# A change to a kernel

A Trainium2 kernel in raw Bass. Each change is traced through the code before it is run; then its result is given, and at the end why.

## The inputs

From the reference program:

~~~python
D_MODEL = 1024
BATCH = 1
SEQ = 256
DEPTH = 2
HEAD_DIM = 64
DIFF_W = (D_MODEL * 3 // 8)
DELTA_W = (D_MODEL * 3 // 8)
CONV_CH = D_MODEL - DIFF_W - DELTA_W
DIFF_HEADS = DIFF_W // HEAD_DIM
DIFF_DIM = HEAD_DIM // 2
DELTA_HEADS = DELTA_W // HEAD_DIM
CONV_WIDTH = 31
SHORT_CONV = 3
CHUNK = 64
Q_BLOCK = 128
D_FF = 4 * D_MODEL
IN_W = 2 * CONV_CH + 3 * DIFF_W + 4 * DELTA_W + 4 * DELTA_HEADS
NORM_EPS = 1e-6
GRID_W = 64
CTX_LEN = 256
N_MIXERS = 2
N_MLA_LAYERS = (DEPTH + N_MIXERS - 1) // N_MIXERS
N_POOL_LAYERS = DEPTH // N_MIXERS
MLA_HEADS = 8
QK_NOPE_DIM = 128
QK_ROPE_DIM = 64
V_HEAD_DIM = 128
Q_LORA_RANK = 384
KV_LORA_RANK = 256
MLA_IN_DIM = Q_LORA_RANK + KV_LORA_RANK + QK_ROPE_DIM
ROPE_THETA = 10000.0
POOL_WINDOWS = (2, 4, 8, 16)
N_POOL_GROUPS = 4
POOL_GROUP_DIM = D_MODEL // N_POOL_GROUPS
PEER_HEADS = 8
PEER_N_KEYS = 128
PEER_N_EXPERTS = PEER_N_KEYS * PEER_N_KEYS
PEER_QUERY_DIM = 256
PEER_HALF = PEER_QUERY_DIM // 2
PEER_TOPK = 16
def setup_inputs(seed=0):
    out = dict(first_inputs(seed))
    for name, value in second_inputs(seed + 1).items():
        if name != "x":
            out[name + "_2"] = value
    return out
def setup_inputs(seed=0):
    import zlib
    import numpy as np
    out = dict(_drawn_inputs(seed))
    spreads = {}
    factors = {'conv_ln_b': 4.242,
     'ctx_2': 8.0,
     'c_ctx_2': 6.676,
     'b_mod_2': 3.368,
     'mla_w_in_2': 2.962,
     'mla_q_norm_2': 8.0,
     'mla_kv_norm_2': 8.0,
     'mla_w_uq_2': 5.65,
     'mla_w_ukv_2': 2.893,
     'mla_w_o_2': 2.788,
     'pool_scale_2': 5.185}
    for name, (base, spread) in spreads.items():
        noise = np.random.default_rng([zlib.crc32(name.encode()), seed]).standard_normal(out[name].shape)
        drawn = base * np.exp(spread * noise) if base else spread * noise
        out[name] = jnp.asarray(drawn.astype(out[name].dtype))
    for name, factor in factors.items():
        out[name] = (out[name] * factor).astype(out[name].dtype)
    return out
~~~

## The kernel

This version passes the check below. Parts that the changes do not touch are left out, as marked.

~~~python
from contextlib import ExitStack
import math
import numpy as np
import concourse.bass as bass
from concourse import mybir
F32 = mybir.dt.float32
F32R = mybir.dt.float32r
U32 = mybir.dt.uint32
BF16 = mybir.dt.bfloat16
ALU = mybir.AluOpType
ACT = mybir.ActivationFunctionType
AX = mybir.AxisListType
P = 128
S = 256
TB = S // P
D = 1024
KT = D // P
# ... lines 18 to 28 left out
RING = 4
SLOT = 2048
SPLIT = KT * S + 4 * D
BANK = 512
# ... lines 33 to 37 left out
PH, TOPK = 8, 16
HH = 2 * PH
WINDOWS = (2, 4, 8, 16)
ALPHA = (2.0 * DEPTH) ** 0.25
NEG = -3.4e38
# ... lines 43 to 51 stand in the diff
class Stream:
    def __init__(self):
        self.base, self.before, self.prior = {}, {}, {}
        g, loads, last = 0, [0] * RING, [None] * RING
        order = []
        for _ in range(DEPTH):
            order += [("mix", MIX_SLOTS), ("ff", FF_SLOTS)]
        peer = lambda l: [(f"qk{l}", QK_SLOTS), (f"early{l}", HALF_SLOTS), (f"exp{l}", EXP_SLOTS), (f"late{l}", HALF_SLOTS)]
# ... lines 60 to 62 left out
        for seg, n in order:
            rep = seen.get(seg, 0)
            seen[seg] = rep + 1
            if rep == 0:
                self.base[seg], self.before[seg] = g, list(loads)
# ... lines 68 to 76 left out
    def ring(self, seg, pos):
        return (pos + (seg[:5] == "early")) % RING
    def loaded(self, seg, pos, lay=None):
        r = self.ring(seg, pos)
        n = 16 * (self.before[seg][r] + pos // RING + 1)
        return n if lay is None else lay * (16 * self.per_layer[r]) + n
    def used(self, seg, pos, lay=None):
        n = self.base[seg] + pos + 1
        return n if lay is None else lay * LAYER_SLOTS + n
STREAM = Stream()
class Jobs:
    def __init__(self, jobs):
        self.n = len(jobs)
        self.at, self.who, self.nth = {}, [], []
        total = {"act": 0, "dve": 0}
        for i, (key, who) in enumerate(jobs):
            assert key not in self.at, key
            self.at[key] = i
# ... lines 95 to 103 left out
    def _at(self, it, per, n):
        return n if it is None else it * per + n
    def give(self, pe, key, it=None):
        i = self.at[key]
# ... lines 108 to 113 left out
    def take(self, eng, who, key, it=None):
        i = self.at[key]
        assert self.who[i] == who and self.nth[i] - 1 == self.next[who] % self.total[who], (key, who)
        self.next[who] += 1
        eng.wait_ge(self.filled, self._at(it, self.n, i + 1))
        return i % NBANK
    def evac(self, eng, key, it=None):
        i = self.at[key]
        w = self.who[i]
        eng.wait_ge(self.read[w], self._at(it, self.total[w], self.nth[i]))
    def peek(self, eng, key, it=None):
        i = self.at[key]
        eng.wait_ge(self.filled, self._at(it, self.n, i + 1))
# ... lines 127 to 164 left out
class Sig:
    def __init__(self, ctx, nc, name, per):
        self.sem, self.per, self.name = ctx.enter_context(nc.semaphore(name)), per, name
    def at(self, n=None, it=None):
# ... lines 169 to 171 left out
class Steps:
    def __init__(self, eng, sem, per, it=None):
        self.eng, self.sem, self.per, self.it, self.n = eng, sem, per, it, 0
# ... lines 175 to 177 left out
    def settle(self):
        self.eng.wait_ge(self.sem, self.n if self.it is None else self.it * self.per + self.n)
# ... lines 180 to 187 left out
    def take(self, *dims):
        n = math.prod(dims)
        v = self.t[:, self.off:self.off + n]
        self.off += n
        assert self.off <= self.t.shape[1], (self.off, self.t.shape)
        return shaped(v, *dims)
def shaped(v, *dims):
    if len(dims) == 1:
        return v
    names = "abcd"[:len(dims)]
    return v.rearrange(f"p ({' '.join(names)}) -> p {' '.join(names)}", **{k: d for k, d in zip(names[1:], dims[1:])})
# ... lines 199 to 257 left out
def plan_memory(nc, ctx, k):
    start = -(-nc.sbuf_base // 32) * 32
    ring = ctx.enter_context(nc.sbuf_tensor("ring", [P, RING * SLOT], F32))
    k.sb = ctx.enter_context(nc.sbuf_tensor("sb", [P, 53200 - RING * SLOT], F32))
    k.alias = lambda name, at, n: nc.alloc_sbuf_tensor_at(name, [P, n], F32R, offset=start + 4 * (RING * SLOT + at), align_bytes=4)
    k.psum = [ctx.enter_context(nc.psum_tensor(f"bank{i}", [P, BANK], F32)) for i in range(8)]
# ... lines 264 to 269 left out
    k.hT = a.take(KT, S)
    k.stat = a.take(16)
    k.zero = a.take(64).bitcast(BF16)
    k.zero_row = a.take(256).bitcast(BF16)
# ... lines 274 to 280 left out
    k.late = k.free - (C_POOL - C_LATE)
# ... lines 282 to 349 left out
class Release:
    def __init__(self, k):
        self.k, self.owed = k, 0
    def owe(self):
        self.owed += 1
    def pay(self, ins):
        if self.owed:
            ins.then_inc(self.k.weights_used, self.owed)
            self.owed = 0
def slot(k, pe, seg, pos, lay=None):
    r = STREAM.ring(seg, pos)
    pe.wait_ge(k.weights_loaded[r], STREAM.loaded(seg, pos, lay))
    return k.ring[r]
def pe_transpose_x(k, pe, J, key, src, lay, rel=None):
# ... lines 364 to 372 left out
def pe_layer(k, pe, lay):
    J, c, ps, rel = k.J1, k.c, k.psum, Release(k)
    wait = lambda sig, n=None: pe.wait_ge(sig.sem, sig.at(n, lay))
# ... lines 376 to 458 left out
    for name, base in (("kn", 3), ("vn", 6)):
# ... lines 460 to 534 left out
    for n in range(4):
# ... lines 536 to 542 left out
        for dr, (tb, par) in enumerate(where):
# ... lines 544 to 548 left out
            if n:
                for p in range(PAIRS):
                    m = pe.matmul(ps[b][rows, p * P:(p + 1) * P], k.nwT[:, dr, tb, p, rows], k.st[:, dr, p, :],
                                  start=False, stop=False, skip_group_check=True)
# ... lines 553 to 592 left out
    for s in range(4):
        w = slot(k, pe, "mix", 14 + s, lay)
        for kk in range(2):
            kt = 2 * s + kk
            for tb in range(TB):
                for half in range(2):
                    m = pe.matmul(ps[4 + 2 * tb + half][:, :], k.hT[:, kt, tb * P:(tb + 1) * P],
                                  w[:, kk * D + half * 512:kk * D + (half + 1) * 512], start=kt == 0, stop=kt == KT - 1)
# ... lines 601 to 603 left out
    rel.owe()
    wait(k.h_scaled, 4)
    pe_transpose_x(k, pe, J, "h2", k.xn, lay, rel)
    J.evac(pe, ("h2", 2), lay)
    J.evac(pe, ("h2", 3), lay)
    pe_experts(k, pe, FF_SLOTS, k.FF, lay, k.y_ff)
    pe.wait_ge(k.mod_added, lay * MOD_OPS + (MOD_OPS + MOD_CHUNKS + 1))
    b = J.give(pe, "mod", lay)
    for t in range(MOD_COLS):
        chunk, at = (t // 16, t % 16) if t < 48 else (MOD_CHUNKS, t - 48)
        m = pe.matmul(ps[b][:, t:t + 64], k.mod_sum[:, chunk, at * P:(at + 1) * P], c["ones"][:, 0:64], start=True, stop=True)
    m.then_inc(J.filled, 1)
    J.evac(pe, "mod", lay)
def pe_transpose_heads(k, pe, J, key, src, lay):
    for i in range(2):
        b = J.give(pe, (key, i), lay)
        for kk in range(2 if i == 0 else 1):
            for tb in range(TB):
# ... lines 622 to 628 stand in the diff
        pe.wait_ge(X.u_split, j)
        for kt in range(KT):
            hi, lo = X.uh[u % 2][:, kt * P:(kt + 1) * P], k.ring_r[u][:, kt * P:(kt + 1) * P]
            for i, (w, h) in enumerate(((hi, X.hh), (hi, k.hT_r), (lo, X.hh))):
                m = pe.matmul(ps[u][:, 0:S], w, h[:, kt, :], start=(kt, i) == (0, 0), stop=(kt, i) == (KT - 1, 2))
        m.then_inc(X.up, 1)
    def down(u, j):
        pe.wait_ge(X.v_split, j)
        pe.wait_ge(X.weighted, j)
        for tb in range(TB):
            t = slice(tb * P, (tb + 1) * P)
            for half in range(2):
                d = slice(half * 512, (half + 1) * 512)
                hi, lo = X.vh[u % 2][:, d], k.ring_r[u][:, D + half * 512:D + (half + 1) * 512]
                for g, w in ((X.gh[u % 2], hi), (X.gh[u % 2], lo), (X.gl[u % 2], hi)):
# ... lines 644 to 650 stand in the diff
        for u in range(4):
            up((u + 1) % 4, base + i * 4 + (u + 2))
            down(u, base + i * 4 + (u + 1))
    for u in range(4):
        if u < 3:
            up(u + 1, base + (n - 4 + u + 2))
        down(u, base + (n - 4 + u + 1))
    for t in range(0 if late is None else EARLY):
        r, half, j = t // 2 % RING, t % 2, late * EARLY + t + 1
        if t == EARLY - 1:
            before_last()
        pe.wait_ge(k.late_split, j)
        pe.wait_ge(k.late_weighted, j)
        for tb in range(TB):
            rows = slice(tb * P, (tb + 1) * P)
            for d in range(2):
                hi = X.late_vh[t % 4][:, d * 512:(d + 1) * 512]
                lo = k.ring_r[r][:, half * D + d * 512:half * D + (d + 1) * 512]
                for g, w in ((X.gh[t % 2], hi), (X.gh[t % 2], lo), (X.gl[t % 2], hi)):
                    m = pe.matmul(ps[4 + 2 * tb + d][:, :], g[:, rows], w, start=False, stop=False, skip_group_check=True)
        m.then_inc(k.weights_used if half else k.late_down, 1)
    pe.matmul(ps[7][:, 0:64], k.zero[:, :], k.zero_row[:, 0:64], start=False, stop=True,
              skip_group_check=True).then_inc(done.sem, 1)
def bc(v, *dims):
    return v.to_broadcast([P] + list(dims))
def dve_evac_h(k, v, J, key, col, lay):
    for i in (1, 3):
        b = J.take(v, "dve", (key, i), lay)
        for kk in range(2):
            kt = 2 * i + kk
            m = v.tensor_scalar(k.hT[:, kt, :], k.psum[b][:, kk * S:(kk + 1) * S], k.vec[:, col + kt:col + kt + 1], None, ALU.mult)
        m.then_inc(J.read["dve"], 1)
def dve_post(k, v, st, lay, which, done):
    v.wait_ge(k.y_rstd.sem, k.y_rstd.at(which + 1, lay))
    v.wait_ge(k.post_loaded, lay * 32 + 32)
    for tb in range(TB):
        for half in range(2):
            t = k.tmp512[half]
            st.link(v.scalar_tensor_tensor(t, k.psum[4 + 2 * tb + half][:, :], k.stat[:, 8 + tb:9 + tb],
# ... lines 690 to 694 left out
def dve_experts(k, v, seg, n, X, lay, factor, static=False, squared=False, aside=None):
    base, chain0 = X.base(lay), lay * (1 if squared else 2 * n + 1)
    def u_low(u, j):
        v.wait_ge(X.u_high, j)
        v.tensor_tensor(k.ring_r[u][:, 0:D], k.ring[u][:, 0:D], X.uh[u % 2].bitcast(F32), ALU.subtract).then_inc(X.u_split, 1)
    def v_low(u, j):
        v.wait_ge(X.v_high, j)
        v.tensor_tensor(k.ring_r[u][:, D:SLOT], k.ring[u][:, D:SLOT], X.vh[u % 2].bitcast(F32), ALU.subtract).then_inc(X.v_split, 1)
# ... lines 703 to 713 left out
    v.tensor_copy(X.hh, k.hT).then_inc(X.chain, 1)
    v.wait_ge(X.chain, chain0 + 1)
    v.tensor_tensor(k.hT_r, k.hT, X.hh.bitcast(F32), ALU.subtract).then_inc(X.h_split, 1)
    u_low(0, base + 1)
    v_low(0, base + 1)
    u_low(1, base + 2)
    def tile(i, u, last=False):
        j = base + i * 4 + (u + 1)
        weight(i, u, j, chain0 + i * 8 + (2 * u + 2))
        if not (last and u > 1):
            u_low((u + 2) % 4, base + i * 4 + (u + 3))
        if aside is not None:
            aside(i, u)
        if not (last and u == 3):
            v_low((u + 1) % 4, base + i * 4 + (u + 2))
    with v.Fori(0, n // 4 - 1) as i:
        for u in range(4):
# ... lines 731 to 736 stand in the diff
    elif t % 2:
        eng.wait_ge(k.weights_used, STREAM.used(f"late{l}", (t - 2) // 2))
    else:
        eng.wait_ge(k.late_down, l * HALF_SLOTS + (t - 2) // 2 + 1)
def dve_late(k, v, X, l):
    for t in range(EARLY):
        r, half, j = t // 2 % RING, t % 2, l * EARLY + t + 1
# ... lines 744 to 746 left out
        v.tensor_tensor(g, X.back[r][:, half * S:(half + 1) * S], k.W[:, :, EXP_SLOTS + t], ALU.mult).then_inc(k.late_g, 1)
        v.wait_ge(k.late_v_high, j)
        w = slice(half * D, (half + 1) * D)
# ... lines 750 to 752 left out
def act_late(k, a, X, l):
    def v_high(t):
        r, half = t // 2 % RING, t % 2
        if half == 0:
            a.wait_ge(k.weights_loaded[r], STREAM.loaded(f"late{l}", t // 2))
        if t < 2:
            a.wait_ge(X.up, X.base(l) + EXP_SLOTS)
        else:
            late_down(k, a, l, t - 2)
        a.activation(X.late_vh[t % 4], k.ring[r][:, half * D:(half + 1) * D], ACT.Copy).then_inc(k.late_v_high, 1)
    v_high(0)
    v_high(1)
    for t in range(EARLY):
        late_down(k, a, l, t)
        a.wait_ge(k.late_g, l * EARLY + t + 1)
        a.activation(X.gh[t % 2], X.late_g[t % 2], ACT.Copy).then_inc(k.late_g_high, 1)
        if t + 2 < EARLY:
            v_high(t + 2)
def dve_layer(k, v, lay):
    J, c, ps = k.J1, k.c, k.psum
    st = Steps(v, k.dve_step, DVE_STEPS, lay)
    wait = lambda sig, n=None: v.wait_ge(sig.sem, sig.at(n, lay))
# ... lines 775 to 973 left out
    def modulation(i, u):
        if u < MOD_CHUNKS:
            v.wait_ge(k.mod_loaded[u], i * 16 + lay * (16 * KT) + 16)
# ... lines 977 to 981 left out
    v.wait_ge(k.sums_zeroed.sem, k.sums_zeroed.at(1, lay))
# ... lines 983 to 987 left out
def act_squares_x(k, a, sa, lay, n0):
    for tb in range(TB):
        a.activation(k.junk, k.x[:, tb, :], ACT.Square, accum_out=k.stat[:, tb:tb + 1]).then_inc(k.h_squares.sem, 1)
        a.wait_ge(k.h_squares.sem, k.h_squares.at(n0 + tb + 1, lay))
# ... lines 992 to 998 left out
def act_y_squares(k, a, lay, n0):
    for i in range(4):
        a.activation(k.junk[:, 0:512], k.psum[4 + i][:, :], ACT.Square, accum_out=k.stat[:, 2 + i:3 + i]).then_inc(k.y_squares.sem, 1)
        a.wait_ge(k.y_squares.sem, k.y_squares.at(n0 + i + 1, lay))
def act_layer(k, a, lay):
    J, ps = k.J1, k.psum
    sa = Steps(a, k.act_step, ACT_STEPS, lay)
    wait = lambda sig, n=None: a.wait_ge(sig.sem, sig.at(n, lay))
    a.dma_start(k.vec[:, :], k.dram["vec1"][bass.ds(lay, 1)].rearrange("a p n -> (a p) n")).then_inc(k.params_loaded, 16)
    a.dma_start(k.row[:, :], k.dram["row1"][bass.ds(lay, 1), :].to_broadcast([P, RCOLS])).then_inc(k.params_loaded, 16)
# ... lines 1009 to 1014 left out
    for tb in range(TB):
        b = J.take(a, "act", ("zb", tb), lay)
        sa.done(a.activation(k.zs[:, tb, :], ps[b][:, 0:384], ACT.Silu))
        a.activation(k.ba[:, tb, :], ps[b][:, 384:408], ACT.Copy).then_inc(J.read["act"], 1)
# ... lines 1019 to 1084 left out
    for i in range(2):
        a.dma_start(k.post[i], k.dram["post1"][bass.ds(lay, 1), i * D:(i + 1) * D].to_broadcast([P, D])).then_inc(k.post_loaded, 16)
# ... lines 1087 to 1096 left out
    a.activation(k.hT[:, 0:2, :], k.cxc[:, :, :], ACT.Silu).then_inc(k.conv_out.sem, 1)
# ... lines 1098 to 1111 left out
def act_experts(k, a, seg, n, X, lay, func, static=False, squared=False):
    base = X.base(lay)
    slay = None if static else lay
    first = STREAM.used(seg, 0, slay)
    def u_high(u, more, j=None):
# ... lines 1117 to 1119 left out
        a.activation(X.uh[u % 2], k.ring[u][:, 0:D], ACT.Copy).then_inc(X.u_high, 1)
    def v_high(u, used=None):
        if used is not None:
            a.wait_ge(k.weights_used, used)
        a.activation(X.vh[u % 2], k.ring[u][:, D:SLOT], ACT.Copy).then_inc(X.v_high, 1)
# ... lines 1125 to 1127 left out
    def tile(i, u, last=False):
        j = base + i * 4 + (u + 1)
        a.wait_ge(X.up, j)
        a.activation(X.r[u % 2], k.psum[u][:, 0:S], func).then_inc(X.acted, 1)
        if squared:
# ... lines 1133 to 1135 left out
            a.activation(X.gh[u % 2], X.g[u % 2], ACT.Copy).then_inc(X.squared, 1)
# ... lines 1137 to 1150 left out
def pool_layer(k, p, lay):
    J, c = k.J1, k.c
    sp = Steps(p, k.pool_step, POOL_STEPS, lay)
    wait = lambda sig, n=None: p.wait_ge(sig.sem, sig.at(n, lay))
# ... lines 1155 to 1208 left out
def sp_layers(k, sp):
    w = k.dram["w1"]
    def load(r, g):
        sp.dma_start(k.ring[r], w[bass.ds(g, 1)].rearrange("a p n -> (a p) n")).then_inc(k.weights_loaded[r], 16)
    def used(pos, lay, seg="mix"):
        sp.wait_ge(k.weights_used, STREAM.used(seg, pos, lay))
    def mod_load(c, g):
        sp.dma_start(k.mod_in[c], k.dram["w_mod"][bass.ds(g, 1)].rearrange("a p n -> (a p) n")).then_inc(k.mod_loaded[c], 16)
    for pos in range(RING):
        load(pos, pos)
    with sp.Fori(0, DEPTH) as lay:
        base = lay * LAYER_SLOTS
        for pos in range(RING, MIX_SLOTS):
            used(pos - RING, lay)
            load(pos % RING, base + pos)
        for j in range(RING):
            used(STREAM.prior[("ff", 0, j)], lay)
            load(j, base + (MIX_SLOTS + j))
        sp.wait_ge(k.h_rstd.sem, k.h_rstd.at(2, lay))
        for c in range(MOD_CHUNKS):
            mod_load(c, lay * (KT * MOD_CHUNKS) + c)
        sp.dma_start(k.ctx[:, :, :], k.dram["ctx"].rearrange("(t p) d -> p t d", p=P)).then_inc(k.ctx_loaded, 16)
        with sp.Fori(0, FF_SLOTS // 4 - 1) as i:
            for u in range(4):
                sp.wait_ge(k.weights_used, STREAM.used("ff", u, lay) + i * 4)
                load(u, base + i * 4 + (MIX_SLOTS + 4 + u))
                if u < MOD_CHUNKS:
                    sp.wait_ge(k.mod_added, lay * MOD_OPS + i * (MOD_CHUNKS + 1) + (MOD_CHUNKS + 1 + u + 2))
                    mod_load(u, lay * (KT * MOD_CHUNKS) + i * MOD_CHUNKS + (MOD_CHUNKS + u))
        for j in range(RING):
            used(FF_SLOTS - RING + j, lay, "ff")
            load(j, base + (LAYER_SLOTS + j))
# ... lines 1241 to 1249 left out
W_GROUPS = S // 4
# ... lines 1251 to 1264 left out
    j += [(("o", MH - 1), "dve")]
    j += [(("g", i), "act") for i in range(2)]
    return j
def peer_jobs():
# ... lines 1269 to 1275 stand in the diff
def pool_jobs():
    j = [(("xt", i), both(i)) for i in range(4)]
    j += [(("z", i), "act") for i in range(4)]
    j += [(("gp", i), both(i)) for i in range(4)]
    j += [(("g", i), "act") for i in range(2)]
    return j
def plan_memory2(k):
    b = Arena(k.sb, k.free)
    k.hot = [shaped(b.take(1024), 2, 4, P)]
    k.rT = b.take(3, S)
    b.take(SPLIT - (b.off - k.late))
# ... lines 1287 to 1292 left out
    hot = b.take(1024)
    k.hot.append(shaped(hot, 2, 4, P))
    work = b.off
    k.W = b.take(S, P)
    m = Arena(k.sb, work)
    k.cmod = m.take(16)
    k.hc = m.take(KT, TOK)
# ... lines 1300 to 1303 left out
    k.kn, k.vv = m.take(MH, TOK), m.take(4, D)
# ... lines 1305 to 1308 left out
    k.oT = k.hT
    n = Arena(k.sb, m.off)
    k.gbc, k.lng, k.lnb, k.diag = n.take(D), n.take(D), n.take(D), n.take(8, P)
    k.ptmp = [k.diag.rearrange("p a b -> p (a b)")[:, i * 512:(i + 1) * 512] for i in range(2)]
    r = Arena(k.sb, work)
    k.qT = r.take(HH, S)
    k.s = r.take(TB, HH, NK)
    k.s2 = r.take(HH, NK)
    k.val, k.ixf = r.take(HH, TOPK), r.take(HH, TOPK)
    k.ix = r.take(HH, TOPK).bitcast(U32)
    k.cand, k.cand2, k.eq = (r.take(PH, TOPK * TOPK) for _ in range(3))
    k.top, k.posf, k.posa, k.posb = (r.take(PH, TOPK) for _ in range(4))
# ... lines 1321 to 1327 stand in the diff
    k.za = [q.take(2, LZ) for _ in range(2)]
    k.pooled = q.take(KT, S)
    k.LZ = LZ
    k.inv_count = q.take(len(WINDOWS), S)
def pe_transpose(k, pe, J, key, src, it=None):
    for i in range(4):
        b = J.give(pe, (key, i), it)
        for kk in range(2):
            for tb in range(TB):
                t = pe.transpose(k.psum[b][:, kk * S + tb * P:kk * S + (tb + 1) * P],
                                 src[:, tb, (2 * i + kk) * P:(2 * i + kk + 1) * P], k.c["ident"])
        t.then_inc(J.filled, 1)
def pe_row(k, pe, J, sig, it=None):
    pe.wait_ge(k.diag_ready.sem, sig)
    for i in range(2):
        b = J.give(pe, (("g", i)), it)
        pe.matmul(k.psum[b][:, :], k.c["ones"], k.diag[:, 4 * i:4 * i + 4, :], start=True, stop=True).then_inc(J.filled, 1)
def pe_out(k, pe, seg, pos0, src):
    for s in range(4):
        w = slot(k, pe, seg, pos0 + s)
        for kk in range(2):
            kt = 2 * s + kk
            for tb in range(TB):
                for half in range(2):
                    m = pe.matmul(k.psum[4 + 2 * tb + half][:, :], src[:, kt, tb * P:(tb + 1) * P],
                                  w[:, kk * D + half * 512:kk * D + (half + 1) * 512], start=kt == 0, stop=kt == KT - 1)
        m.then_inc(k.weights_used, 1)
    pe.matmul(k.psum[0][:, 0:64], k.zero[:, :], k.zero_row[:, 0:64], start=True, stop=True).then_inc(k.y2_acc.sem, 1)
def pe_mla(k, pe):
    J, c, ps = k.J2, k.c, k.psum
    pe.wait_ge(k.ctx_loaded, 16 * DEPTH)
    pe_transpose(k, pe, J, "ct", k.ctx)
    pe.wait_ge(k.x_done.sem, k.x_done.at(1, DEPTH - 1))
# ... lines 1361 to 1363 left out
    rel = Release(k)
    for t, key in enumerate([("zq", 0), ("zq", 1), ("zq", 2), ("zk", 0), ("zk", 1), "zr"]):
        w = slot(k, pe, "mla", t // 2)
        n = S if t < 3 else TOK
        b = J.give(pe, key)
        for kt in range(KT):
            m = pe.matmul(ps[b][:, 0:n], w[:, (t % 2) * D + kt * P:(t % 2) * D + (kt + 1) * P], k.hc[:, kt, 0:n],
                          start=kt == 0, stop=kt == KT - 1)
            if kt == 0:
                rel.pay(m)
        m.then_inc(J.filled, 1)
        if t % 2:
            rel.owe()
    pe.wait_ge(k.z_squares, 1)
    b = J.give(pe, "sq")
    for i in range(3):
        m = pe.matmul(ps[b][:, 0:S], c["ones"], k.zsq[:, i, :], start=i == 0, stop=i == 2)
        rel.pay(m) if i == 0 else None
# ... lines 1382 to 1391 left out
    for i in range(6):
        b = J.give(pe, ("uq", i))
        for kk in range(2):
            t = 2 * i + kk
            w = slot(k, pe, "mla", 3 + t // 5)
# ... lines 1397 to 1416 left out
        for kt in range(2):
# ... lines 1418 to 1421 left out
    for i in range(8):
        tok, half = i // 2, i % 2
        b = J.give(pe, ("uv", i))
        for kt in range(2):
            m = pe.matmul(ps[b][:, :], k.zkv[:, kt, tok * P:(tok + 1) * P], w[:, kt * D + half * 512:kt * D + (half + 1) * 512],
                          start=kt == 0, stop=kt == 1)
            rel.pay(m) if kt == 0 else None
        m.then_inc(J.filled, 1)
    rel.owe()
# ... lines 1431 to 1433 left out
    def score(n):
# ... lines 1435 to 1440 left out
        rel.pay(m)
# ... lines 1442 to 1465 left out
    pe_row(k, pe, J, 1)
    J.evac(pe, ("g", 1))
    pe_out(k, pe, "mla", 8, k.oT)
def pe_peer(k, pe, l):
    J, c, ps = k.J3, k.c, k.psum
# ... lines 1471 to 1475 left out
    rel = Release(k)
    for i in range(8):
        w = slot(k, pe, seg, i)
        b = J.give(pe, ("q", i), l)
        for kk in range(2):
            for kt in range(KT):
                m = pe.matmul(ps[b][:, kk * S:(kk + 1) * S], w[:, kk * D + kt * P:kk * D + (kt + 1) * P], k.hT[:, kt, :],
                              start=kt == 0, stop=kt == KT - 1)
                rel.pay(m) if kt == 0 else None
        m.then_inc(J.filled, 1)
        rel.owe()
    w = slot(k, pe, seg, 8)
    J.evac(pe, ("q", 6), l)
    J.evac(pe, ("q", 7), l)
    for i in range(8):
        tb, part = i // 4, i % 4
        b = J.give(pe, ("s", i), l)
        for a in range(4):
            hh = 4 * part + a
            m = pe.matmul(ps[b][:, a * P:(a + 1) * P], k.qT[:, hh, tb * P:(tb + 1) * P], w[:, hh * P:(hh + 1) * P], start=True, stop=True)
# ... lines 1496 to 1502 stand in the diff
            m = pe.matmul(ps[b][:, 0:S], w[:, (t % 2) * D + kt * P:(t % 2) * D + (kt + 1) * P], k.hT[:, kt, :],
                          start=kt == 0, stop=kt == KT - 1)
            rel.pay(m) if kt == 0 else None
        m.then_inc(J.filled, 1)
        if t % 2:
            rel.owe()
    for i, (arr, n) in enumerate(((0, 2), (2, 1))):
        if i == 0:
            pe.wait_ge(k.sel_ready.sem, k.sel_ready.at(2, l))
        b = J.give(pe, ("rt", i), l)
        for a in range(n):
            for tb in range(TB):
                m = pe.transpose(ps[b][:, a * S + tb * P:a * S + (tb + 1) * P],
                                 k.sel[:, tb, arr + a, :, :].rearrange("p h k -> p (h k)"), c["ident"])
                rel.pay(m)
# ... lines 1518 to 1537 stand in the diff
    pe_transpose(k, pe, J, "xt", k.x)
    J.evac(pe, ("xt", 2))
    J.evac(pe, ("xt", 3))
    rel = Release(k)
    for i in range(4):
        w = slot(k, pe, "pool", i)
        b = J.give(pe, ("z", i))
        for kk in range(2):
            for kt in range(KT):
                m = pe.matmul(ps[b][:, kk * S:(kk + 1) * S], w[:, kk * D + kt * P:kk * D + (kt + 1) * P], k.hT[:, kt, :],
                              start=kt == 0, stop=kt == KT - 1)
                rel.pay(m) if kt == 0 else None
        m.then_inc(J.filled, 1)
        rel.owe()
    w = slot(k, pe, "pool", 4)
    for g in range(4):
        pe.wait_ge(k.pooled_ready, g + 1)
        b = J.give(pe, ("gp", g))
        for dt in range(2):
            for kt in range(2):
                o = (g * 4 + dt * 2 + kt) * P
                m = pe.matmul(ps[b][:, dt * S:(dt + 1) * S], w[:, o:o + P], k.pooled[:, 2 * g + kt, :], start=kt == 0, stop=kt == 1)
                rel.pay(m)
        m.then_inc(J.filled, 1)
    rel.owe()
# ... lines 1563 to 1565 left out
    for i in range(2):
        b = J.give(pe, ("g", i))
        m = pe.matmul(ps[b][:, 0:64], k.zero[:, :], k.zero_row[:, 0:64], start=True, stop=True)
        rel.pay(m)
        pe.matmul(ps[b][:, :], k.c["ones"], k.diag[:, 4 * i:4 * i + 4, :], start=True, stop=True).then_inc(J.filled, 1)
    J.evac(pe, ("g", 1))
    pe_out(k, pe, "pool", 5, k.hT)
def mod_evac(k, eng, J, who, key, dst, shift, scale, it=None):
    for i in range(4):
        if J.who[J.at[(key, i)]] != who:
            continue
        b = J.take(eng, who, (key, i), it)
        for kk in range(2):
            kt = 2 * i + kk
            src = k.psum[b][:, kk * S:(kk + 1) * S]
            if who == "dve":
                m = eng.tensor_scalar(dst(kt), src, scale[:, kt:kt + 1], shift[:, kt:kt + 1], ALU.mult, ALU.add)
            else:
                m = eng.activation(dst(kt), src, ACT.Identity, scale=scale[:, kt:kt + 1], bias=shift[:, kt:kt + 1])
        m.then_inc(J.read[who], 1)
def dve_diag(k, v, col, n):
    v.tensor_tensor(k.diag[:, :, :], bc(k.c["ident"].unsqueeze(1), KT, P), bc(col.unsqueeze(2), KT, P), ALU.mult)\
     .then_inc(k.diag_ready.sem, 1)
def dve_post_norm(k, v, sd, J, n, it=None):
    J.evac(v, ("g", 1), it)
    for tb in range(TB):
        for half in range(2):
            t = k.ptmp[half]
            xs = k.x[:, tb, half * 512:(half + 1) * 512]
            sd.link(v.tensor_tensor(t, k.psum[4 + 2 * tb + half][:, :], k.gbc[:, half * 512:(half + 1) * 512], ALU.mult))
# ... lines 1596 to 1618 left out
def dve_affine(k, v, sd, J, n, it=None):
# ... lines 1620 to 1638 left out
    J, ps = k.J2, k.psum
# ... lines 1640 to 1714 left out
def dve_peer(k, v, sd, l):
    J = k.J3
    mod_evac(k, v, J, "dve", "xt", lambda kt: k.hT[:, kt, :], k.hshift[:, 2 * l, :], k.hscale[:, 2 * l, :], l)
    dve_affine(k, v, sd, J, 2 * l, l)
    for i in range(1, 8, 2):
        b = J.take(v, "dve", ("q", i), l)
        v.tensor_copy(k.qT[:, 2 * i:2 * i + 2, :], shaped(k.psum[b][:, :], 2, S)).then_inc(J.read["dve"], 1)
    for tb in range(TB):
# ... lines 1723 to 1742 left out
        v.wait_ge(k.gate2_exp.sem, k.gate2_exp.at(tb + 1, l))
# ... lines 1744 to 1748 left out
    base = l * W_GROUPS
    def onehots(i, u, first):
        if not first:
            v.wait_ge(k.w_filled, i * 4 + (base + u - 1))
        hot = k.hot[u % 2]
        v.tensor_tensor(hot[:, 0, :, :], bc(k.c["iota"].unsqueeze(1), 4, P),
                        bc(k.rT[:, 1, bass.ds(i * 16 + u * 4, 4)].unsqueeze(2), 4, P), ALU.is_equal)
        for t in range(4):
            col = i * 16 + (u * 4 + t)
            m = v.tensor_scalar(hot[:, 1, t, :], k.c["iota"], k.rT[:, 0, bass.ds(col, 1)], k.rT[:, 2, bass.ds(col, 1)],
                                ALU.is_equal, ALU.mult)
        m.then_inc(k.hot_ready, 1)
    for u in range(4):
        onehots(0, u, u < 2)
    with v.Fori(1, W_GROUPS // 4) as i:
# ... lines 1764 to 1769 stand in the diff
    v.wait_ge(k.late_weighted, (l + 1) * EARLY)
    dve_diag(k, v, k.mod[:, l, G2:G2 + 8], 2 * l + 2)
    v.wait_ge(k.y_exp.sem, l + 1)
    dve_post_norm(k, v, sd, J, 2 * l + 1, l)
def dve_pool(k, v, sd):
    J = k.J4
    L = k.LZ
    v.memset(k.zp[:, :, :], 0.0).then_inc(k.zp_cleared, 1)
    mod_evac(k, v, J, "dve", "xt", lambda kt: k.hT[:, kt, :], k.hshift[:, 1, :], k.hscale[:, 1, :])
    dve_diag(k, v, k.mod[:, 1, G1:G1 + 8], 3)
    dve_affine(k, v, sd, J, 1)
    for g, w in enumerate(WINDOWS):
# ... lines 1782 to 1788 left out
        first = 8 - w // 2
        if g == 0:
            v.wait_ge(k.counts_loaded, 16)
        sd.link(v.tensor_tensor(k.pooled[:, 2 * g:2 * g + 2, :], src[:, :, first:first + S], bc(k.inv_count[:, g:g + 1, :], 2, S), ALU.mult))
        v.tensor_tensor(k.pooled[:, 2 * g:2 * g + 2, :], k.pooled[:, 2 * g:2 * g + 2, :], k.zp[:, 2 * g:2 * g + 2, 8:8 + S],
                        ALU.subtract).then_inc(k.pooled_ready, 1)
    for g in (1, 3):
        b = J.take(v, "dve", ("gp", g))
        for dt in range(2):
            m = v.tensor_scalar(k.hT[:, 2 * g + dt, :], k.psum[b][:, dt * S:(dt + 1) * S],
# ... lines 1799 to 1802 left out
def act_gate_row(k, a, J, n, it=None):
    for i in range(2):
        a.dma_start((k.lng, k.lnb)[i], k.dram["ln"][n:n + 1, i * D:(i + 1) * D].to_broadcast([P, D])).then_inc(k.ln_loaded, 16)
    for i in range(2):
        b = J.take(a, "act", ("g", i), it)
        a.activation(k.gbc[:, i * 512:(i + 1) * 512], k.psum[b][:, :], ACT.Copy).then_inc(J.read["act"], 1)
def act_mla(k, a, sa):
    J, ps = k.J2, k.psum
# ... lines 1811 to 1814 left out
    def copy(key, dst, n, **kw):
        b = J.take(a, "act", key)
        a.activation(dst, n(ps[b]) if callable(n) else ps[b][:, 0:n], kw.pop("func", ACT.Copy), **kw).then_inc(J.read["act"], 1)
# ... lines 1818 to 1851 left out
def act_peer(k, a, sa, l):
    J = k.J3
    a.wait_ge(k.x2_done.sem, 2 * l + 1)
    a.wait_ge(k.h_columns, 1)
    mod_evac(k, a, J, "act", "xt", lambda kt: k.hT[:, kt, :], k.hshift[:, 2 * l, :], k.hscale[:, 2 * l, :], l)
    for i in range(0, 8, 2):
        b = J.take(a, "act", ("q", i), l)
        a.activation(k.qT[:, 2 * i:2 * i + 2, :], shaped(k.psum[b][:, :], 2, S), ACT.Copy).then_inc(J.read["act"], 1)
    for i in range(8):
        tb, part = i // 4, i % 4
        b = J.take(a, "act", ("s", i), l)
        a.activation(k.s[:, tb, 4 * part:4 * part + 4, :], shaped(k.psum[b][:, :], 4, NK), ACT.Copy).then_inc(J.read["act"], 1)
# ... lines 1864 to 1870 stand in the diff
        a.activation(k.early[:, t, :], k.psum[b][:, 0:S], ACT.Gelu).then_inc(J.read["act"], 1)
        if t % 4 == 3:
            J.evac(a, ("eu", t), l)
            a.dma_start(k.spill[bass.ds(t // 4, 1)].rearrange("a p n -> (a p) n"),
                        k.early[:, t - 3:t + 1, :].rearrange("p a b -> p (a b)")).then_inc(k.early_out, 16)
    for i, (arr, n) in enumerate(((0, 2), (2, 1))):
# ... lines 1877 to 1887 stand in the diff
    act_gate_row(k, a, J, 2 * l + 1, l)
def act_pool(k, a, sa):
    J = k.J4
    a.wait_ge(k.x2_done.sem, 2)
    a.dma_start(k.inv_count[:, :, :], k.dram["const"][:, C_POOL:CONST].rearrange("p (w s) -> p w s", s=S)).then_inc(k.counts_loaded, 16)
    mod_evac(k, a, J, "act", "xt", lambda kt: k.hT[:, kt, :], k.hshift[:, 1, :], k.hscale[:, 1, :])
    a.wait_ge(k.zp_cleared, 1)
    for i in range(4):
        b = J.take(a, "act", ("z", i))
        a.activation(k.zp[:, 2 * i:2 * i + 2, 8:8 + S], shaped(k.psum[b][:, :], 2, S), ACT.Copy).then_inc(J.read["act"], 1)
    for g in (0, 2):
        b = J.take(a, "act", ("gp", g))
        for dt in range(2):
            m = a.activation(k.hT[:, 2 * g + dt, :], k.psum[b][:, dt * S:(dt + 1) * S], ACT.Copy,
# ... lines 1902 to 1908 left out
    p.wait_ge(k.ln_rstd.sem, n + 1)
LN_EPS = 1e-5
def sp_second(k, sp, upto=9):
    def load(r, src):
        sp.dma_start(k.ring[r], src).then_inc(k.weights_loaded[r], 16)
# ... lines 1914 to 1920 stand in the diff
        early, normal = HALF_SLOTS, HALF_SLOTS + EXP_SLOTS
        experts = k.dram["experts"][l]
        return [(f"qk{l}", QK_SLOTS, k.dram["w2"][off:off + QK_SLOTS]), (f"early{l}", HALF_SLOTS, experts[0:early]),
                (f"exp{l}", EXP_SLOTS, experts[early:normal]), (f"late{l}", HALF_SLOTS, experts[normal:normal + HALF_SLOTS])]
    w2 = k.dram["w2"]
    segments = [("mla", MLA_SLOTS, w2[0:12])] + peer(0, 12) + [("pool", POOL_SLOTS, w2[21:30])] + peer(1, 30)
    for seg, n, src in segments[:{2: 1, 3: 5, 4: 6}.get(upto, 10)]:
        for pos in range(0 if seg == "mla" else RING):
            used(STREAM.prior[(seg, 0, pos)])
            load(STREAM.ring(seg, pos), src[pos])
            if seg[:4] == "late" and pos in (1, 2):
                read_back(int(seg[4]), 2 * pos - 2)
                read_back(int(seg[4]), 2 * pos - 1)
        if n == EXP_SLOTS:
            with sp.Fori(1, n // 4) as i:
                for u in range(4):
                    sp.wait_ge(k.weights_used, i * 4 + (STREAM.used(seg, u) - 4))
                    load(u, src[bass.ds(i * 4 + u, 1)].rearrange("a p n -> (a p) n"))
        else:
            for pos in range(RING, n):
                used(STREAM.base[seg] + pos - RING)
                load(STREAM.ring(seg, pos), src[pos])
                if seg[:4] == "late":
                    read_back(int(seg[4]), pos)
class Pass:
    def __init__(self, k, ctx, nc, name, n, at, hi):
# ... lines 1947 to 1950 left out
        self.r, self.g = ([k.sb[:, at + (2 * j + i) * S:at + (2 * j + i + 1) * S] for i in range(2)] for j in range(2))
        hidden = k.alias(f"{name}_hidden", at, 4 * S)
        self.gh, self.gl = ([hidden[:, (2 * j + i) * S:(2 * j + i + 1) * S] for i in range(2)] for j in range(2))
        high = k.alias(f"{name}_high", hi, SPLIT)
        self.hh = shaped(high[:, 0:KT * S], KT, S)
        flat = k.sb[:, hi:hi + SPLIT]
        self.back = [flat[:, KT * S + s * 512:KT * S + (s + 1) * 512] for s in range(RING)]
        self.uh, self.vh = ([high[:, KT * S + (2 * j + i) * D:KT * S + (2 * j + i + 1) * D] for i in range(2)] for j in range(2))
        self.late_vh = [high[:, 0:D], high[:, D:2 * D]] + self.vh
        self.late_g = self.g
    def base(self, lay):
        return lay * self.n
def build(nc, dram, out, upto=9):
    with ExitStack() as ctx:
# ... lines 1965 to 1968 left out
        sem = lambda n: ctx.enter_context(nc.semaphore(n))
# ... lines 1970 to 2019 left out
        k.y_exp = sig("y_exp", 2)
# ... lines 2021 to 2031 left out
        k.s_max = sem("s_max")
        k.s_filled = sem("s_filled")
        k.s_read = sem("s_read")
        k.p_ready = sem("p_ready")
        k.hot_ready = sem("hot_ready")
# ... lines 2037 to 2046 stand in the diff
        k.dve2_step = sem("dve2_step")
        k.pool2_step = sem("pool2_step")
        k.dve_step = sem("dve_step")
        k.act_step = sem("act_step")
        k.pool_step = sem("pool_step")
# ... lines 2052 to 2068 left out
        k.PX = Pass(k, ctx, nc, "peer_pass", EXP_SLOTS, k.exp_at, k.late)
# ... lines 2070 to 2072 left out
        def _(sp):
# ... lines 2074 to 2078 left out
            if upto == 1:
                sp.wait_ge(k.x_done.sem, k.x_done.at(1, 1))
# ... lines 2081 to 2088 left out
        def _(pe):
            pe.wait_ge(k.start_loaded, 32)
            pe.wait_ge(k.zeroed, 2)
            with pe.Fori(0, DEPTH) as lay:
# ... lines 2093 to 2102 left out
        def _(v):
            v.memset(k.zero[:, :], 0.0).then_inc(k.zeroed, 1)
            v.memset(k.zero_row[:, :], 0.0).then_inc(k.zeroed, 1)
            v.memset(k.mod_raw[:, :, :], 0.0).then_inc(k.mod_added, MOD_CHUNKS + 1)
            v.wait_ge(k.start_loaded, 32)
            with v.Fori(0, DEPTH) as lay:
# ... lines 2109 to 2239 left out
~~~

## The check

Each version is built for the chip and then run in the instruction-level simulator with its race detector on. The run must end, and the outputs must be finite and agree with the reference within bounds. A version can fail by a data race, a semaphore race, a deadlock, NaN or inf, wrong values, a read of memory that it has not written, or a refusal by the build. The simulator fills memory that was never written with NaN and refuses most reads of bytes that still belong to an earlier tile.

## Change 1, to the kernel above

~~~diff
--- before.py
+++ after.py
@@ -43,9 +43,10 @@
 MIX_SLOTS, FF_SLOTS = 4 + 10 + 4, F_FF // P
 LAYER_SLOTS = MIX_SLOTS + FF_SLOTS
 MLA_SLOTS, QK_SLOTS, EXPERTS, POOL_SLOTS = 12, 9, 128, 9
-EARLY = 28
+EARLY_SELECT, EARLY_BUILD = 28, 16
+EARLY = EARLY_SELECT + EARLY_BUILD
 EXP_SLOTS, HALF_SLOTS = EXPERTS - EARLY, EARLY // 2
-EARLY_GROUPS = EARLY // 4
+SELECT_GROUPS, BUILD_GROUPS = EARLY_SELECT // 4, EARLY_BUILD // 4
 MOD_CHUNKS = 3
 MOD_OPS = KT * (MOD_CHUNKS + 1)
 MOD_COLS = 48 + 16
@@ -622,7 +623,7 @@
                 m = pe.transpose(k.psum[b][:, kk * S + tb * P:kk * S + (tb + 1) * P],
                                  src[:, tb, (2 * i + kk) * P:(2 * i + kk + 1) * P], k.c["ident"])
         m.then_inc(J.filled, 1)
-def pe_experts(k, pe, n, X, lay, done, late=None, before_last=None):
+def pe_experts(k, pe, n, X, lay, done, late=None, before_last=None, rel=None):
     ps = k.psum
     base = X.base(lay)
     def up(u, j):
@@ -644,7 +645,9 @@
                     m = pe.matmul(ps[4 + 2 * tb + half][:, :], g[:, t], w, start=False, stop=False, skip_group_check=True)
         m.then_inc(k.weights_used, 1)
     for b in range(4):
-        pe.matmul(ps[4 + b][:, :], k.zero[:, :], k.zero_row[:, :], start=True, stop=False, skip_group_check=True)
+        m = pe.matmul(ps[4 + b][:, :], k.zero[:, :], k.zero_row[:, :], start=True, stop=False, skip_group_check=True)
+        if rel is not None:
+            rel.pay(m)
     pe.wait_ge(X.h_split, lay + 1)
     up(0, base + 1)
     with pe.Fori(0, n // 4 - 1) as i:
@@ -731,6 +734,10 @@
             tile(i, u)
     for u in range(4):
         tile(n // 4 - 1, u, True)
+def early_written(k, eng, l):
+    eng.wait_ge(k.early_out, 16 * SELECT_GROUPS * (l + 1))
+    for i in range(2):
+        eng.wait_ge(k.early2_out[i], 16 * (BUILD_GROUPS // 2) * (l + 1))
 def late_down(k, eng, l, t):
     if t < 2:
         eng.wait_ge(k.weights_used, STREAM.used(f"exp{l}", EXP_SLOTS - 2 + t))
@@ -1269,7 +1276,7 @@
     j = [(("xt", i), both(i)) for i in range(4)]
     j += [(("q", i), both(i)) for i in range(8)]
     j += [(("s", i), "act") for i in range(8)]
-    j += [(("eu", t), "act") for t in range(EARLY)]
+    j += [(("eu", t), "act") for t in range(EARLY_SELECT)]
     j += [(("rt", i), "act") for i in range(2)]
     j += [(("g", i), "act") for i in range(2)]
     return j
@@ -1321,7 +1328,8 @@
     k.pos, k.pa_, k.pb_ = (r.take(PH, TOPK).bitcast(U32) for _ in range(3))
     k.gsum = r.take(PH)
     k.sel = r.take(TB, 3, PH, TOPK)
-    k.early = r.take(EARLY, S)
+    k.early = r.take(EARLY_SELECT, S)
+    k.early2 = [shaped(k.sb[:, k.late + i * 4 * S:k.late + (i + 1) * 4 * S], 4, S) for i in range(2)]
     q = Arena(k.sb, work)
     LZ = S + 24
     k.zp = q.take(KT, LZ)
@@ -1496,7 +1504,7 @@
             rel.pay(m)
         m.then_inc(J.filled, 1)
     rel.owe()
-    for t in range(EARLY):
+    for t in range(EARLY_SELECT):
         w = slot(k, pe, f"early{l}", t // 2)
         b = J.give(pe, ("eu", t), l)
         for kt in range(KT):
@@ -1518,20 +1526,30 @@
         m.then_inc(J.filled, 1)
     J.evac(pe, ("rt", 1), l)
     base = l * W_GROUPS
-    def group(i, u, first):
-        pe.wait_ge(k.hot_ready, i * 4 + (base + u + 1))
-        if not first:
-            pe.wait_ge(k.w_read, i * 4 + (base + u - 3))
+    for g in range(W_GROUPS):
+        pe.wait_ge(k.hot_ready, base + g + 1)
+        if g >= 4:
+            pe.wait_ge(k.w_read, base + g - 3)
         for t in range(4):
-            m = pe.matmul(ps[u][:, t * P:(t + 1) * P], k.hot[u % 2][:, 0, t, :], k.hot[u % 2][:, 1, t, :], start=True, stop=True)
+            m = pe.matmul(ps[g % 4][:, t * P:(t + 1) * P], k.hot[g % 2][:, 0, t, :], k.hot[g % 2][:, 1, t, :], start=True, stop=True)
         m.then_inc(k.w_filled, 1)
-    for u in range(4):
-        group(0, u, True)
-    with pe.Fori(1, W_GROUPS // 4) as i:
-        for u in range(4):
-            group(i, u, False)
+        e, part = g // 4, g % 4
+        t, b = EARLY_SELECT + e, 4 + e % 4
+        if part == 0:
+            w = slot(k, pe, f"early{l}", t // 2)
+            if e >= 4:
+                pe.wait_ge(k.up_read, l * EARLY_BUILD + e - 3)
+        for kt in (2 * part, 2 * part + 1):
+            m = pe.matmul(ps[b][:, 0:S], w[:, (t % 2) * D + kt * P:(t % 2) * D + (kt + 1) * P], k.hT[:, kt, :],
+                          start=kt == 0, stop=kt == KT - 1)
+            rel.pay(m) if kt == 0 else None
+        if part == 3:
+            m.then_inc(k.up_filled, 1)
+            if t % 2:
+                rel.owe()
+    pe.wait_ge(k.up_read, (l + 1) * EARLY_BUILD)
     pe.wait_ge(k.w_read, base + W_GROUPS)
-    pe_experts(k, pe, EXP_SLOTS, k.PX, l, k.y_exp, l, lambda: pe_row(k, pe, J, 2 * l + 2, l))
+    pe_experts(k, pe, EXP_SLOTS, k.PX, l, k.y_exp, l, lambda: pe_row(k, pe, J, 2 * l + 2, l), rel)
 def pe_pool(k, pe):
     J, ps = k.J4, k.psum
     pe.wait_ge(k.x2_done.sem, 2)
@@ -1764,6 +1782,7 @@
         for u in range(4):
             onehots(i, u, False)
     v.wait_ge(k.w_read, base + W_GROUPS)
+    early_written(k, v, l)
     dve_experts(k, v, f"exp{l}", EXP_SLOTS, k.PX, l,
                 lambda i, u: k.W[:, :, bass.ds(i * 4 + u, 1)].rearrange("p t a -> p (t a)"), static=True)
     dve_late(k, v, k.PX, l)
@@ -1864,7 +1883,7 @@
     def gates(tb):
         a.wait_ge(k.gate2_arg.sem, k.gate2_arg.at(tb + 1, l))
         a.activation(k.sel[:, tb, 2, :, :], k.sel[:, tb, 2, :, :], ACT.Exp).then_inc(k.gate2_exp.sem, 1)
-    for t in range(EARLY):
+    for t in range(EARLY_SELECT):
         if t in GATES_BEFORE:
             gates(GATES_BEFORE.index(t))
         b = J.take(a, "act", ("eu", t), l)
@@ -1877,11 +1896,22 @@
         b = J.take(a, "act", ("rt", i), l)
         a.activation(k.rT[:, arr:arr + n, :], shaped(k.psum[b][:, 0:n * S], n, S), ACT.Copy).then_inc(J.read["act"], 1)
     base = l * W_GROUPS
-    a.wait_ge(k.early_out, 16 * EARLY_GROUPS * (l + 1))
-    with a.Fori(0, W_GROUPS // 4) as i:
-        for u in range(4):
-            a.wait_ge(k.w_filled, i * 4 + (base + u + 1))
-            a.activation(k.W[:, bass.ds(i * 16 + u * 4, 4), :], shaped(k.psum[u][:, :], 4, P), ACT.Copy).then_inc(k.w_read, 1)
+    a.wait_ge(k.early_out, 16 * SELECT_GROUPS * (l + 1))
+    for g in range(W_GROUPS):
+        a.wait_ge(k.w_filled, base + g + 1)
+        a.activation(k.W[:, 4 * g:4 * g + 4, :], shaped(k.psum[g % 4][:, :], 4, P), ACT.Copy).then_inc(k.w_read, 1)
+        e = g // 4
+        if g % 4 == 3:
+            quad = e // 4
+            a.wait_ge(k.up_filled, l * EARLY_BUILD + e + 1)
+            if e % 4 == 0 and quad >= 2:
+                a.wait_ge(k.early2_out[quad % 2], 16 * (BUILD_GROUPS // 2 * l + quad // 2))
+            a.activation(k.early2[quad % 2][:, e % 4, :], k.psum[4 + e % 4][:, 0:S], ACT.Gelu).then_inc(k.up_read, 1)
+            if e % 4 == 3:
+                at = SELECT_GROUPS + quad
+                a.wait_ge(k.up_read, l * EARLY_BUILD + e + 1)
+                a.dma_start(k.spill[at:at + 1].rearrange("a p n -> (a p) n"),
+                            k.early2[quad % 2].rearrange("p a b -> p (a b)")).then_inc(k.early2_out[quad % 2], 16)
     act_experts(k, a, f"exp{l}", EXP_SLOTS, k.PX, l, ACT.Gelu, static=True)
     act_late(k, a, k.PX, l)
     a.wait_ge(k.late_weighted, (l + 1) * EARLY)
@@ -1914,7 +1944,7 @@
     def used(g):
         sp.wait_ge(k.weights_used, g + 1)
     def read_back(l, s):
-        sp.wait_ge(k.early_out, 16 * EARLY_GROUPS * (l + 1))
+        early_written(k, sp, l)
         sp.dma_start(k.PX.back[s % RING], k.spill[s // 2:s // 2 + 1].rearrange("a p n -> (a p) n")[:, s % 2 * 512:s % 2 * 512 + 512])\
           .then_inc(k.early_back[s % RING], 16)
     def peer(l, off):
@@ -2037,10 +2067,12 @@
         k.w_filled = sem("w_filled")
         k.w_read = sem("w_read")
         k.early_out = sem("early_out")
+        k.early2_out = [sem(f"early2_out{i}") for i in range(2)]
+        k.up_filled, k.up_read = sem("up_filled"), sem("up_read")
         k.early_back = [sem(f"early_back{r}") for r in range(RING)]
         k.late_g, k.late_g_high, k.late_weighted = sem("late_g"), sem("late_g_high"), sem("late_weighted")
         k.late_v_high, k.late_split, k.late_down = sem("late_v_high"), sem("late_split"), sem("late_down")
-        k.spill = nc.dram_tensor("spill", (EARLY_GROUPS, P, 4 * S), F32, kind="Internal").ap()
+        k.spill = nc.dram_tensor("spill", (SELECT_GROUPS + BUILD_GROUPS, P, 4 * S), F32, kind="Internal").ap()
         k.pooled_ready = sem("pooled_ready")
         k.ln_loaded = sem("ln_loaded")
         k.zp_cleared = sem("zp_cleared")
~~~

### Trace

1. The hunks in order.
- Constants: EARLY = 28+16 = 44, HALF_SLOTS 22, EXP_SLOTS 84, SELECT_GROUPS 7, BUILD_GROUPS 4.
- `pe_experts`: `rel` is paid on the zero matmuls of banks 4-7.
- `early_written`: waits on `early_out` and on two `early2_out` semaphores.
- Jobs: "eu" stays at 28.
- Memory: `k.early` stays at 28×S; `k.early2` is two views of 1024 floats at `k.late`.
- `pe_peer`: the W build is unrolled to 64 groups, with a quarter of an up projection after each, in banks 4-7, under `up_filled` and `up_read`.
- `dve_peer` and `read_back`: both call `early_written`.
- `act_peer`: unrolled, with Gelu into `early2` and a spill DMA.
- `build`: four new semaphores; `spill` has 11 groups.

2. Slot arithmetic. The total is 22+84+22 = 128 = EXPERTS. Does the ring phase still hold? Early uses `(pos + 1) % RING`: qk's nine slots end on ring 0, so early begins on ring 1. Its last pos 21 lands on ring 2, as pos 13 did before. EXP_SLOTS 84 is divisible by 4, so `load(u, ...)` in the `Fori(1, n // 4)` keeps ring u. Late pos 21 lands on ring 1, as pos 13 did. The last early users of rings 0..3 are pos 19, 20, 21 and 18, all reachable through `STREAM.prior`, whose filling is left out. The phases agree.

3. Release counts. `used` needs one increment per slot. Select owes after t=1,3..27: 14 slots, the last paid on the first `rt` transpose. Build has t = 28+e and owes at part 3 of odd t: e=1,3..15, eight slots. Each is paid at `kt == 0` of the next e. The last, owed at g=63, has no later up matmul. Is it lost? No: `if rel is not None: rel.pay(m)` on the bank-4 zero matmul pays it before any expert `down` increments `weights_used`. Total 22. No matmul gets two increments, because the paid one is kt=0 and `up_filled` sits on kt=7.

4. Can PE starve on a weight? At e=2, slot pos 15 needs its load, which waits for use of pos 11, paid in select. At e=14, pos 21 needs pos 17 used: owed at e=7 and paid at e=8. SP then loads exp pos 2 on ring 2 only after pos 21 is paid, which needs only PE progress up to the zero matmuls. Before those, PE waits for `up_read` and `w_read`, which ACT raises without SP. No cycle here.

5. W build by hand, l=0. g=0..3 take no `w_read` wait; `J.evac(pe, ("rt", 1), l)` precedes them, and ACT reads rt 1 after all the eu jobs in banks 0-3. g=4 waits `w_read` >= 1, so bank 0 has been read. g=63 waits 60, so group 59 in bank 3 has been read. For l=1, base=64 shifts all equally. DVE still waits `w_filled` of g-1 before rewriting `hot[g%2]`, which covers group g-2. `w_filled` sits on the last hot matmul, and the Trainium skill's TensorE page says matmuls complete in program order.

6. Up banks. e=0..3 write banks 4..7. e=4 waits `up_read` >= 1, e=15 waits 12, which is e=11's read of bank 7. The group of a bank stays open while matmuls start groups in banks 0-3. Would those clear its bits? The Trainium skill's PSUM page says `first_mm` clears only the bank of its output, so the sums survive. Before e=0 of l=0, banks 4-7 were last read in MLA's post norm; the x transposes at the start of peer use that result, although the exact wait is in omitted lines. At the end, `pe.wait_ge(k.up_read, (l + 1) * EARLY_BUILD)` precedes the zero matmuls.

7. ACT against PE. At g=3 ACT needs `up_filled` 1. PE puts that matmul right after hot group 3, which needs no later ACT read. At g=7 PE's hot group needs `w_read` 4, given before ACT's g=3 Gelu; e=1's fill needs no `up_read`. At e=4 PE needs `up_read` 1, given at g=3. The last trip, g=63, waits `up_filled` 16. It closes without a cycle.

8. `early2` reuse. Quad 0 writes buffer 0, quad 1 buffer 1, quad 2 waits `early2_out[0]` >= 16(2l+1), quad 3 the same on [1]. Before each DMA, `a.wait_ge(k.up_read, l * EARLY_BUILD + e + 1)` waits for the Gelu writes to complete. Only one DMA per semaphore is in flight at a wait, so the count is unambiguous as the DMA page warns it must be. Finals are 32(l+1) each, matching 16·2·(l+1). Spill rows are 7..10, within 11.

9. Who else owns `k.late` .. +2048 floats? PX `high` starts there: `hh` covers exactly 8·256 = 2048, `uh` and `back` begin at +2048, and `vh` at +4096. ACT's first `u_high` therefore misses `early2`. DVE writes `hh` after `early_written(k, v, l)`, so all four spill reads have landed. `late_vh[0..1]` come after that. Do `hot[0]` and `rT` overlap? They sit at `k.free` = `k.late` + (C_POOL - C_LATE), whose value is left out; an overlap needs that difference below 2048. The printed lines cannot show it. W begins at `work`, beyond SPLIT, and does not overlap.

10. Is `hT` intact until e=15? DVE writes `hT_r`, possibly the same bytes, only after `early_written`, which implies all Gelus and hence all up matmuls. `hT` was already needed there by `X.hh`'s copy, so nothing else in peer may spoil it.

11. Late half. t runs 0..43, `W[:, :, EXP_SLOTS + t]` reaches column 127. `late_down` gets 22 increments per l, matching `l * HALF_SLOTS`. `read_back` takes s=0..21, spill row s//2 up to 10, and waits for both kinds of spill. `early_back` waits in `dve_late` are omitted, as is the host packing of experts; neither is in the diff. W is still guarded from the `k.early` bytes by the `early_out` wait of 112(l+1).

12. Weighing. Counts, banks, releases and spills all close. The riskiest access is `early2` at `k.late`: the DVE `hh` write is closed by `early_written`, while distance to `hot[0]` rests on an unseen constant. No fault follows from the printed lines, so the forecast is a pass.

Verdict before the run: it passes the check (chance of passing: 80 in 100).

### Result

The version passed the check. It also gave the right result on a Trainium2 chip.

## Why change 1 passed

A near version failed with a semaphore race:

~~~text
SemaphoreRace: Activation (I-12891) waits for semaphore $168 early_out >= 128, which can be met by Activation (I-12838) (incremented it to 128) and also by Activation (I-12880) (incremented it to 144): on hardware the wait may pass after either.
~~~

From that version to this one (the hunks that bear on the fault; one other is left out):

~~~diff
--- before.py
+++ after.py
@@ -735,4 +735,8 @@
     for u in range(4):
         tile(n // 4 - 1, u, True)
+def early_written(k, eng, l):
+    eng.wait_ge(k.early_out, 16 * SELECT_GROUPS * (l + 1))
+    for i in range(2):
+        eng.wait_ge(k.early2_out[i], 16 * (BUILD_GROUPS // 2) * (l + 1))
 def late_down(k, eng, l, t):
     if t < 2:
@@ -1779,5 +1783,5 @@
             onehots(i, u, False)
     v.wait_ge(k.w_read, base + W_GROUPS)
-    v.wait_ge(k.early_out, 16 * EARLY_GROUPS * (l + 1))
+    early_written(k, v, l)
     dve_experts(k, v, f"exp{l}", EXP_SLOTS, k.PX, l,
                 lambda i, u: k.W[:, :, bass.ds(i * 4 + u, 1)].rearrange("p t a -> p (t a)"), static=True)
@@ -1893,6 +1897,5 @@
         a.activation(k.rT[:, arr:arr + n, :], shaped(k.psum[b][:, 0:n * S], n, S), ACT.Copy).then_inc(J.read["act"], 1)
     base = l * W_GROUPS
-    out0 = EARLY_GROUPS * l
-    a.wait_ge(k.early_out, 16 * (out0 + EARLY_SELECT // 4))
+    a.wait_ge(k.early_out, 16 * SELECT_GROUPS * (l + 1))
     for g in range(W_GROUPS):
         a.wait_ge(k.w_filled, base + g + 1)
@@ -1903,11 +1906,11 @@
             a.wait_ge(k.up_filled, l * EARLY_BUILD + e + 1)
             if e % 4 == 0 and quad >= 2:
-                a.wait_ge(k.early_out, 16 * (out0 + EARLY_SELECT // 4 + quad - 1))
+                a.wait_ge(k.early2_out[quad % 2], 16 * (BUILD_GROUPS // 2 * l + quad // 2))
             a.activation(k.early2[quad % 2][:, e % 4, :], k.psum[4 + e % 4][:, 0:S], ACT.Gelu).then_inc(k.up_read, 1)
             if e % 4 == 3:
-                at = EARLY_SELECT // 4 + quad
+                at = SELECT_GROUPS + quad
                 a.wait_ge(k.up_read, l * EARLY_BUILD + e + 1)
                 a.dma_start(k.spill[at:at + 1].rearrange("a p n -> (a p) n"),
-                            k.early2[quad % 2].rearrange("p a b -> p (a b)")).then_inc(k.early_out, 16)
+                            k.early2[quad % 2].rearrange("p a b -> p (a b)")).then_inc(k.early2_out[quad % 2], 16)
     act_experts(k, a, f"exp{l}", EXP_SLOTS, k.PX, l, ACT.Gelu, static=True)
     act_late(k, a, k.PX, l)
@@ -1942,5 +1945,5 @@
         sp.wait_ge(k.weights_used, g + 1)
     def read_back(l, s):
-        sp.wait_ge(k.early_out, 16 * EARLY_GROUPS * (l + 1))
+        early_written(k, sp, l)
         sp.dma_start(k.PX.back[s % RING], k.spill[s // 2:s // 2 + 1].rearrange("a p n -> (a p) n")[:, s % 2 * 512:s % 2 * 512 + 512])\
           .then_inc(k.early_back[s % RING], 16)
@@ -2065,9 +2068,10 @@
         k.w_read = sem("w_read")
         k.early_out = sem("early_out")
+        k.early2_out = [sem(f"early2_out{i}") for i in range(2)]
         k.up_filled, k.up_read = sem("up_filled"), sem("up_read")
         k.early_back = [sem(f"early_back{r}") for r in range(RING)]
         k.late_g, k.late_g_high, k.late_weighted = sem("late_g"), sem("late_g_high"), sem("late_weighted")
         k.late_v_high, k.late_split, k.late_down = sem("late_v_high"), sem("late_split"), sem("late_down")
-        k.spill = nc.dram_tensor("spill", (EARLY_GROUPS, P, 4 * S), F32, kind="Internal").ap()
+        k.spill = nc.dram_tensor("spill", (SELECT_GROUPS + BUILD_GROUPS, P, 4 * S), F32, kind="Internal").ap()
         k.pooled_ready = sem("pooled_ready")
         k.ln_loaded = sem("ln_loaded")
~~~

The easiest thing to break was the reuse of the two `early2` buffers. At e=8 (quad 2), ACT overwrites buffer 0, which quad 0's spill DMA reads. By then quad 1's DMA, issued at e=7, may also be in flight.

The near version counted both on `early_out`. Layer 0's seven select spills bring it to 112, quad 0's DMA to 128 and quad 1's to 144. The quad 2 wait was `16 * (out0 + EARLY_SELECT // 4 + quad - 1)` = 16·8 = 128. The message names exactly that value: I-12838 brings it to 128 and I-12880 to 144. By those totals the ids are quad 0's and quad 1's DMAs.

The message says that the wait may pass after either, and the Trainium skill's DMA page gives the rule: each DMA's +16 arrives as separate engine completions, so two in flight on one semaphore can fill a count before the first has finished.

`then_inc(k.early2_out[quad % 2], 16)` gives each buffer its own semaphore. The wait is `16 * (BUILD_GROUPS // 2 * l + quad // 2)`, 16 at l=0 and 48 at l=1. The next DMA on the same semaphore is issued only after that wait. `early_written` then waits for full totals, 112(l+1) and 32(l+1) twice, before DVE writes `hh` or SP reads the spill back. The near version on a chip: not run.

The trace in hindsight. The forecast was right. Step 8 decided it: one DMA per `early2_out` semaphore is in flight at each reuse wait, with 16(2l+1) before quads 2 and 3 and 32(l+1) at the end. Steps 3, 5, 6 and 7 close the releases and bank handovers. Step 9 left open whether `hot[0]` lies within 2048 floats of `k.late`, and steps 2, 6 and 11 rested partly on left-out lines: `STREAM.prior`, the start wait of peer, and the waits in `dve_late`. The pass in simulator and on the chip found no fault in those places. Step 12 ranked the placement of `early2` at `k.late` as riskiest; the near version failed at the subject of step 8, the buffer's reuse by ACT.

To carry over. When a change adds double-buffered DMAs to an existing completion semaphore, check each partial-count wait for a second DMA already issued on it. If one exists and its increments are not ordered after those that the wait counts, the count does not show which buffer is free.
